# A change to a kernel

A Trainium2 kernel in Tile. Each change is traced through the code before it is run; then its result is given, and at the end why.

## The inputs

From the reference program:

~~~python
D_MODEL = 1024
BATCH = 1
SEQ = 256
DEPTH = 1
CTX_LEN = 256
GRID_W = 64
EPS = 1e-6
ML_WIDTH = D_MODEL // 2
ML_HEADS = 4
ML_HEAD_DIM = ML_WIDTH // ML_HEADS
ML_CHUNK = 128
GLA_WIDTH = D_MODEL - ML_WIDTH
GLA_HEADS = 4
GLA_DV = GLA_WIDTH // GLA_HEADS
GLA_KEY_WIDTH = GLA_WIDTH // 2
GLA_DK = GLA_KEY_WIDTH // GLA_HEADS
GLA_RANK = 16
GLA_TAU = 16.0
GLA_CHUNK = 64
CONV_W = 3
MIX_WIDTH = ML_WIDTH + GLA_WIDTH
PROJ_WIDTHS = (ML_WIDTH, ML_WIDTH, ML_WIDTH, ML_WIDTH, 4 * ML_HEADS,
               GLA_KEY_WIDTH, GLA_KEY_WIDTH, GLA_WIDTH, GLA_WIDTH, 2 * GLA_RANK)
P_TOTAL = sum(PROJ_WIDTHS)
PEER_HEADS = 8
PEER_NKEYS = 128
PEER_EXPERTS = PEER_NKEYS * PEER_NKEYS
PEER_TOPK = 16
PEER_QDIM = 256
PEER_BLOCK = 128
DEPTH_2 = 2
HEAD_DIM = 64
ROPE_THETA = 10000.0
ATTN_SCALE = HEAD_DIM ** -0.5
Q_BLOCK = 128
ATT_WIDTH = D_MODEL // 2
ATT_HEADS = ATT_WIDTH // HEAD_DIM
ATT_KV_HEADS = ATT_HEADS // 4
ATT_GROUP = ATT_HEADS // ATT_KV_HEADS
NA_WIDTH = D_MODEL // 4
def setup_inputs(seed=0):
    out = dict(first_inputs(seed))
    for name, value in second_inputs(seed + 1).items():
        if name != "x":
            out[name + "_2"] = value
    return out
def setup_inputs(seed=0):
    import zlib
    import numpy as np
    out = dict(_drawn_inputs(seed))
    spreads = {}
    factors = {'norm1_g': 7.104,
     'ml_norm_g': 28.588,
     'gla_alpha_b': 6.839,
     'gla_norm_g': 8.0,
     'norm2_g': 6.04,
     'norm_f_g': 2.727,
     'ctx_2': 3.488,
     'norm_gain_2': 8.0,
     'b_mod_2': 4.913,
     'att_q_gain_2': 8.0,
     'att_k_gain_2': 8.0,
     'pool_scale_2': 8.0,
     'na_q_gain_2': 8.0,
     'na_k_gain_2': 8.0,
     'na_rpb_2': 26.56}
    for name, (base, spread) in spreads.items():
        noise = np.random.default_rng([zlib.crc32(name.encode()), seed]).standard_normal(out[name].shape)
        drawn = base * np.exp(spread * noise) if base else spread * noise
        out[name] = jnp.asarray(drawn.astype(out[name].dtype))
    for name, factor in factors.items():
        out[name] = (out[name] * factor).astype(out[name].dtype)
    return out
~~~

## The kernel

This version passes the check below. Parts that the changes do not touch are left out, as marked.

~~~python
from contextlib import ExitStack
from itertools import islice
import numpy as np
import concourse.bass as bass
import concourse.tile as tile
# ... lines 6 to 11 stand in the diff
ALU = mybir.AluOpType
AX = mybir.AxisListType
PSUM = bass.MemoryType.PSUM
EPS = 1e-6
P = 128
T = 256
D = 1024
NEG = -1e30
PAIRS = [(a, b) for a in range(16) for b in range(16 // (a + 1))]
NC = len(PAIRS)
def cand_runs():
    runs, col, a = [], 0, 0
    while a < 16:
        nb = 16 // (a + 1)
        n = 1
        while a + n < 16 and 16 // (a + n + 1) == nb:
            n += 1
        runs.append((col, a, n, nb))
# ... lines 30 to 32 left out
class Builder:
    def __init__(self, tc, A, out, dbg=None, stop=None):
        self.tc, self.nc, self.A, self.out = tc, tc.nc, A, out
        self.dbg_t, self.stop, self.acc_tag = dbg or {}, stop, "acc"
        self.plan, self.ready1 = [], []
        self.pin = self.pin_in = lambda ins: ins
    def dbg(self, name, ap):
        if name in self.dbg_t:
            self.nc.gpsimd.dma_start(self.dbg_t[name], ap)
    def load(self, pool, shape, name, src=None, eng=None, dtype=F32, **kw):
        t = pool.tile(shape, dtype, name=name, **kw)
        (eng or self.nc.scalar).dma_start(t, self.A[name] if src is None else src)
        return t
    def rsqrt(self, pool, v, n, scale, tag, mul=1.0):
# ... lines 47 to 52 left out
    def split(self, src, low=None):
# ... lines 54 to 56 left out
        H = self.st.tile([P, 1024], F32R, name="wH", tag="wH", bufs=self.nsplit)
        L = self.st.tile([P, 1024], F32R, name="wL", tag="wL", bufs=self.nsplit)
# ... lines 59 to 61 left out
    def piece(self, src, low=None):
        if self.ready1:
            r = self.ready1.pop(0)
        else:
            r = self.split(src, low)
        if self.plan and not self.ready1:
            self.ready1.append(self.split(self.plan.pop(0)))
        for g, n in self.side:
            for _ in range(n):
                next(g, None)
        return r
    def stream(self, nsplit, nraw):
        self.nsplit, self.nraw, self.side = nsplit, nraw, []
        p = self.tc.tile_pool(name="stream", bufs=1, reuse_waits="tile")
        return p
    def finish(self):
        gens = [g for g, _ in self.side]
        self.side = []
# ... lines 80 to 85 left out
    def mm3(self, ps, a, b, start, stop):
        mm = self.nc.tensor.matmul
        mm(ps, a[0], b[1], start=start, stop=False)
        mm(ps, a[0], b[0], start=False, stop=False)
        mm(ps, a[1], b[0], start=False, stop=stop)
    def acc(self, shape=(P, 512), name="acc"):
        return self.pp.tile(list(shape), F32, name=name, tag=self.acc_tag, bufs=4)
    def ps(self, shape=(P, 512), name="ps"):
        return self.pp.tile(list(shape), F32, name=name, tag="ps", bufs=4)
    def run(self, gen):
        while True:
            try:
                next(gen)
            except StopIteration as e:
                return e.value
    def tok_gen(self, src, h, cols, n=512, low=None, order=None, hold=1):
        kk = 1024 // n
# ... lines 103 to 120 left out
    def T_gen(self, src, h, spans, n=512):
        kk = 1024 // n
# ... lines 123 to 135 left out
    def proj_T(self, *a, **k):
        return self.run(self.T_gen(*a, **k))
# ... lines 138 to 140 left out
        c = self.cp.tile([P, 8, n], F32, name=name + "P", tag="condP", bufs=1)
# ... lines 142 to 146 left out
        self.nc.scalar.activation(dst, src, AF.Tanh, scale=0.5)
# ... lines 148 to 169 left out
    def mod_pool(self, pool, nmod, nmraw):
        self.mp, self.nmod, self.nmraw = pool, nmod, nmraw
# ... lines 172 to 174 left out
        ps = self.ps((P, 4, 2), name="mcps")
# ... lines 176 to 178 left out
    def row(self, dst, cols):
        nc = self.nc
        d = self.mp.tile([P, 4, P], F32, name="modR", tag="mraw", bufs=self.nmraw)
        for b in range(4):
            nc.vector.tensor_scalar(d[:, b], self.ident, cols[:, b:b + 1], None, op0=ALU.mult)
        ps = self.ps(name="mrps")
        nc.tensor.matmul(ps, self.one.to_broadcast([P, P]), d.rearrange("p b f -> p (b f)"),
                         start=True, stop=True)
        nc.scalar.copy(dst, ps)
    def rms_unit(self, pool, x, xn=None, junk=None, ms=None):
        nc = self.nc
        if ms is not None:
            if xn is None:
                xn = pool.tile([P, 2, D], F32, name="nxn", tag="nxn", bufs=1)
            for tb in range(2):
                r = pool.tile([P, 1], F32, name="nr", tag="nr", bufs=2)
                nc.vector.scalar_tensor_tensor(r, ms[:, tb, 0:1], EPS, ms[:, tb, 1:2], op0=ALU.add, op1=ALU.add)
                nc.gpsimd.tensor_tensor(r, r, self.half[:, 0:1], op=ALU.pow)
                nc.vector.tensor_scalar(xn[:, tb, :512], x[:, tb, :512], r, None, op0=ALU.mult)
                nc.scalar.activation(xn[:, tb, 512:], x[:, tb, 512:], AF.Copy, scale=r)
            return xn
        ss = pool.tile([P, 2], F32, name="nss", tag="nss", bufs=2)
        if xn is None:
            xn = pool.tile([P, 2, D], F32, name="nxn", tag="nxn", bufs=1)
        junk = xn if junk is None else junk
        nc.scalar.activation(junk[:, 0], x[:, 0], AF.Square, accum_out=ss[:, 0:1])
        nc.vector.scalar_tensor_tensor(junk[:, 1], x[:, 1], 1.0, x[:, 1], op0=ALU.mult, op1=ALU.mult,
                                       accum_out=ss[:, 1:2])
        r = self.rsqrt(pool, ss, 2, 1.0 / D, "n")
        nc.vector.tensor_scalar(xn[:, 0], x[:, 0], r[:, 0:1], None, op0=ALU.mult)
        nc.scalar.activation(xn[:, 1], x[:, 1], AF.Copy, scale=r[:, 1:2])
        return xn
    def flips(self, xn):
        for kp in range(4):
            ps = self.ps((P, 2, T), name="nps")
            for tb in range(2):
                for kk in range(2):
                    k = 2 * kp + kk
                    self.nc.tensor.transpose(ps[:, kk, tb * P:(tb + 1) * P], xn[:, tb, k * P:(k + 1) * P],
                                             self.ident)
            yield kp, ps
    def affine(self, pool, src, k, A, B, h, c0):
        nc = self.nc
        d0, d1 = h[0][:, k, c0:c0 + T], h[1][:, k, c0:c0 + T]
        hf = pool.tile([P, T], F32, name="nhf", tag="nhf", bufs=3)
        nc.scalar.activation(d0, src, AF.Identity, scale=A(k), bias=B(k))
        nc.vector.tensor_scalar(hf, src, A(k), B(k), op0=ALU.mult, op1=ALU.add)
        (nc.gpsimd if k % 2 else nc.vector).tensor_sub(d1, hf, d0.bitcast(F32))
    def norm_gen(self, pool, xn, A, B, h):
        for kp, ps in self.flips(xn):
            for kk in range(2):
                self.affine(pool, ps[:, kk], 2 * kp + kk, A, B, h, 0)
            yield
    def build(self):
        with ExitStack() as es:
            pool = lambda name, bufs=1, **kw: es.enter_context(self.tc.tile_pool(name=name, bufs=bufs, **kw))
            self.cp = pool("const")
            self.xp = pool("x")
            self.pp = pool("psum", space=PSUM)
            with self.stream(3, 3) as self.st:
# ... lines 239 to 247 stand in the diff
        self.ident = self.load(cp, [P, P], "ident")
        self.sel2 = self.load(cp, [P, 2], "sel2")
        self.one = cp.tile([P, 1], F32, name="one")
        nc.gpsimd.memset(self.one, 1.0)
        self.bcol = self.load(cp, [P, 48], "b_cols")
        self.bcol2 = self.load(cp, [P, 2, 24], "b_cols_2")
# ... lines 254 to 260 stand in the diff
        es = ExitStack()
        pool = lambda name, s=es, **kw: s.enter_context(tc.tile_pool(name=name, bufs=1, reuse_waits="tile", **kw))
        with es:
            mx = self.mx = pool("mx")
            er = ExitStack()
            hp = pool("hp", er, side="right")
            h = [hp.tile([P, 8, 512], F32R, name=f"hT{i}") for i in range(2)]
            self.front(h)
            em = ExitStack()
            self.mod_pool(pool("mixmod", em, side="right"), 1, 2)
            self.g1 = self.gr = self.mo = self.gv = self.gkT = None
            eg = ExitStack()
            gla = self.gla(pool("gla", eg))
            self.side = [(self.later(), 1), (gla, 2)]
# ... lines 275 to 278 left out
            for _ in gla:
                pass
            eg.close()
# ... lines 282 to 304 left out
    def add_out(self, pool, src, h, x, g, dst=None, low=None, late=None, ms=None):
        nc = self.nc
        def add(c, out):
            cs = slice(c * 512, (c + 1) * 512)
            for tb in range(2):
# ... lines 310 to 312 left out
                if ms is not None:
                    nc.scalar.activation(t, x[:, tb, cs], AF.Square, scale=D ** -0.5,
                                         accum_out=ms[:, tb, c:c + 1])
                if dst is not None:
                    nc.sync.dma_start(dst[0, tb * P:(tb + 1) * P, cs], x[:, tb, cs])
        if late:
            gens = [self.tok_gen(src[c], h, [0, P], order=late[0]) for c in range(2)]
# ... lines 320 to 326 left out
    def front(self, h):
        nc, tc, A = self.nc, self.tc, self.A
        m1, m2 = (self.cp.tile([P, 2, 8, 2], F32, name=f"m{i}") for i in (1, 2))
        a1 = self.cp.tile([P, 8, 2], F32, name="a1")
        self.a2, self.m2 = self.cp.tile([P, 8], F32, name="a2"), m2
        with tc.tile_pool(name="np", bufs=1, side="right") as npool:
# ... lines 333 to 336 left out
            ctx = npool.tile([P, 2, D], F32, name="ctx")
            xT = npool.tile([P, 2, 8, T], F32, name="xT")
            n1g = self.load(self.cp, [P, 8], "norm1_g")
            def unit(i):
                two = lambda t: t.rearrange("p (a k) t -> p a (k t)", a=2)
                to, junk = (ctx, two(h[0][:, 0:4])) if i else (two(xT[:, 1]), None)
                for kp, ps in self.flips(self.rms_unit(npool, (self.x, ctx)[i], to, junk)):
                    (nc.scalar.copy if kp % 2 else nc.vector.tensor_copy)(xT[:, i, 2 * kp:2 * kp + 2], ps)
            def affine(c):
                k = slice(4 * c, 4 * c + 4)
                nc.vector.scalar_tensor_tensor(a1[:, k], m1[:, 1, k], 1.0,
                                               n1g[:, k, None].to_broadcast([P, 4, 2]),
                                               op0=ALU.add, op1=ALU.mult)
                for k in range(4 * c, 4 * c + 4):
                    for i in range(2):
                        self.affine(npool, xT[:, i, k], k, lambda k: a1[:, k, i:i + 1],
                                    lambda k: m1[:, 0, k, i:i + 1], h, i * T)
# ... lines 354 to 377 left out
        for _ in range(3):
# ... lines 379 to 392 left out
    def w_in(self, mx, h, first):
        nc, A = self.nc, self.A
        L, LC = (0, T), (0, 512)
# ... lines 396 to 450 left out
    def head_norm(self, pool, src, gain, tag, mul, sq=("hsq", 1)):
# ... lines 452 to 455 left out
        nc.vector.reduce_sum(ss, sq, axis=AX.X)
# ... lines 457 to 461 left out
        nc, tc, A = self.nc, self.tc, self.A
# ... lines 463 to 488 left out
        for _, x, t in todo:
# ... lines 490 to 492 left out
        for _, x, t in todo:
# ... lines 494 to 561 left out
        for tb in range(2):
# ... lines 563 to 590 left out
    def ml_scans(self, gp):
# ... lines 592 to 602 left out
        def scan(dst, src, op):
            lo, hi = slice(0, 32), slice(32, 64)
            o2, o5 = (lambda q, n: one[q].to_broadcast([32, n])), 512
# ... lines 606 to 617 left out
        for tb in range(4):
# ... lines 619 to 623 left out
    def mlstm(self, lp):
        nc, A = self.nc, self.A
# ... lines 626 to 629 left out
        for h in range(4):
# ... lines 631 to 640 left out
            for d in range(2):
# ... lines 642 to 661 left out
                E.append(e)
                yield
            for tb in range(2):
                o = self.acc((P, 2, P + 1), name="mlo")
                for d in range(2):
                    sbs = [2, 3] + ([0] if d == 0 and tb == 0 else [1] if d == 1 and tb == 1 else [0, 1])
                    for i, sb in enumerate(sbs):
# ... lines 669 to 671 left out
                nc.scalar.activation(dn, o[:, :, P:], AF.Abs)
                nc.vector.tensor_tensor(dn[:, :, 0], dn[:, :, 0], en[:, tb, h::32], op=ALU.max)
                nc.vector.reciprocal(dn, dn)
                hd = hml[:, tb, h]
                nc.vector.tensor_scalar(hd, o[:, 0, :P], dn[:, 0], None, op0=ALU.mult)
                nc.vector.scalar_tensor_tensor(hd, o[:, 1, :P], dn[:, 1], hd, op0=ALU.mult, op1=ALU.add)
        while self.mo is None:
            yield
        for tb in range(2):
            self.head_norm(lp, hml[:, tb], mg, "ml", 0.5)
# ... lines 682 to 688 stand in the diff
        vals, idx = t_([P, 8, 2, 16], "tkv"), t_([P, 8, 2, 16], "tki", U32)
        for r in range(16):
            v, ix, s = vals[:, r // 2, r % 2], idx[:, r // 2, r % 2], S[:, r]
            V.max(v[:, 0:8], s)
            V.max_index(ix[:, 0:8], v[:, 0:8], s)
            V.match_replace(s, v[:, 0:8], s, -3.0e38)
            V.max(v[:, 8:16], s)
            V.max_index(ix[:, 8:16], v[:, 8:16], s)
            yield
        xf = t_([P, 8, 2, 16], "tkf")
        V.tensor_copy(xf, idx)
        V.tensor_scalar(xf[:, :, 0], xf[:, :, 0], 128.0, None, op0=ALU.mult)
        yield
        cand, ec = t_([P, 8, NC], "tkc"), t_([P, 8, NC], "tke")
        for dst, src in ((cand, vals), (ec, xf)):
            for col, a0, n, nb in cand_runs():
                V.tensor_tensor(dst[:, :, col:col + n * nb].rearrange("p h (a b) -> p h a b", b=nb),
                                src[:, :, 0, a0:a0 + n, None].to_broadcast([P, 8, n, nb]),
                                src[:, :, 1, None, :nb].to_broadcast([P, 8, n, nb]), op=ALU.add)
            yield
        bv, bi, bf = t_([P, 8, 16], "tkbv"), t_([P, 8, 16], "tkbi", U32), t_([P, 8, 16], "tkbf")
        for h in range(8):
            V.max(bv[:, h, 0:8], cand[:, h])
            V.max_index(bi[:, h, 0:8], bv[:, h, 0:8], cand[:, h])
            V.match_replace(cand[:, h], bv[:, h, 0:8], cand[:, h], -3.0e38)
            V.max(bv[:, h, 8:16], cand[:, h])
            V.max_index(bi[:, h, 8:16], bv[:, h, 8:16], cand[:, h])
            if h % 2:
                yield
        V.tensor_copy(bf, bi)
        e = t_([P, 8, 16], "tkes")
        for h in range(8):
            oh = t_([P, 16, NC], "tkoh", bufs=2)
            V.tensor_tensor(oh, self.iota[:, None, :NC].to_broadcast([P, 16, NC]),
                            bf[:, h, :, None].to_broadcast([P, 16, NC]), op=ALU.is_equal)
            yield
            V.tensor_tensor(oh, oh, ec[:, h, None, :].to_broadcast([P, 16, NC]), op=ALU.mult)
            yield
# ... lines 727 to 740 stand in the diff
        V.reduce_sum(sm[:, :, 0], g, axis=X)
        V.reciprocal(sm, sm)
        V.tensor_tensor(g, g, sm.to_broadcast([P, 8, 16]), op=ALU.mult)
        yield
# ... lines 745 to 781 stand in the diff
                with tc.tile_pool(name="qk", bufs=1, reuse_waits="tile") as qk:
# ... lines 783 to 789 stand in the diff
                            ps = self.ps((P, 4, P), name="scps")
                            for b in range(4):
# ... lines 792 to 909 stand in the diff
    def mod2(self, l, c, dst):
        return self.mod_gen(self.cd2, self.A["w_mod_2"][l, c],
                            lambda m: self.mod_cols(dst, m, self.bcol2[:, l, 4 * c:4 * c + 4]))
    def scale2(self, l):
        self.nc.vector.scalar_tensor_tensor(self.a[l], self.mcols[l][:, 1], 1.0,
# ... lines 915 to 928 stand in the diff
            yield
            for g, cols in zip(self.gates[0] + self.gates[1], (gc[0][:, b, 0], gc[0][:, b, 1], gc[1][:, b, 0])):
                self.row(g[:, d], cols)
                yield
    def open2(self):
        nc = self.nc
        bp = self.bp = self.es2.enter_context(
            self.tc.tile_pool(name="b2", bufs=1, side="right", reuse_waits="tile"))
        self.g2 = [bp.tile([P, 512], F32, name="g2row", tag="gated", bufs=2) for _ in range(2)]
        self.gates = [[bp.tile([P, D], F32, name=f"gate{l}{i}") for i in range(2 - l)] for l in range(2)]
        self.gain2 = self.load(bp, [P, 2, 8], "norm_gain_2")
        self.rope = self.load(bp, [P, 2, 2, 64], "rope")
        self.a = [bp.tile([P, 8, 2], F32, name=f"b2a{l}") for l in range(2)]
        for l in range(2):
            self.scale2(l)
        return bp
    def pool2(self, es, name, side="left"):
        return es.enter_context(self.tc.tile_pool(name=name, bufs=1, side=side, reuse_waits="tile"))
    def first_norm(self, pool, out):
        nc, x = self.nc, self.x
        row = self.load(pool, [P, D], "normf", src=self.A["normf"].to_broadcast([P, D]))
        xn = pool.tile([P, 2, D], F32, name="fxn")
        ss = [pool.tile([P, 2], F32, name=f"fss{i}") for i in range(2)]
        for tb in range(2):
# ... lines 953 to 960 left out
        r1 = self.rsqrt(pool, ss[0], 2, 1.0 / D, "f")
# ... lines 962 to 980 left out
    def context(self):
        A, R = self.A, "right"
        pool = lambda es, name: self.pool2(es, name, R)
        k0 = pool(self.es2, "kc0")
        self.Kc = [self.keys2(k0)]
        ctx = k0.tile([P, 2, D], F32, name="ctx_2")
        ms = k0.tile([P, 2, 2], F32, name="ctx_ms")
        load = lambda: self.nc.scalar.dma_start(ctx, A["ctx_2"])
        def norm(l, e, h):
            p = pool(e, "cn")
            self.rms_unit(p, ctx, ctx, h[1].rearrange("p (a k) t -> p a (k t)", a=2), ms if l else None)
            yield
            yield from self.norm2(l, 1, p, ctx, h)
        def parts(es, name):
            p = pool(es, name)
            return p, [p.tile([P, 8, T], F32R, name=f"{name}{i}") for i in range(2)]
        load()
        with ExitStack() as ec:
            cp, cat = parts(ec, "ccat")
            with ExitStack() as eq:
                Q = self.queries2(pool(eq, "cq"))
                with ExitStack() as eh:
                    _, h = parts(eh, "ch")
                    with ExitStack() as e:
                        yield from norm(0, e, h)
                    load()
# ... lines 1007 to 1020 stand in the diff
                _, h = parts(eh, "ch2")
# ... lines 1022 to 1029 stand in the diff
                qp = self.pool2(es, "xq")
                K, Q, cat = self.keys2(qp), self.queries2(qp), []
                hp = self.pool2(es, "xh")
                h = [hp.tile([P, 8, T], F32R, name=f"xh{i}") for i in range(2)]
                with ExitStack() as e:
# ... lines 1035 to 1057 stand in the diff
                self.run(self.project(l, 0, self.pool2(et, "xt"), h, K, Q, attend))
                self.run(self.add_out(self.bp, A["w_out_2"][l], cat, self.x, self.gates[l][0],
                                      self.out if l else None, late=((0, 1, 2, 3), 3), ms=None if l else self.ms))
            self.dbg(f"xl{l}", self.x)
    def project(self, l, i, lt, h, K, Q, after=None):
        nc, A = self.nc, self.A
        W = A["w_in_2"][l]
        k, nk, av, nv = K
        if i == 0:
            self.plan = [W[c][j] for c in range(3) for j in range(4)] + [A["w_nv_2"][l][j] for j in range(2)]
            self.plan += [A["w_gate_2"][l, c][j] for c in range(4) for j in range(2)]
            self.plan += [A["w_out_2"][l][c][j] for js in ((0, 1, 2), (3,)) for c in range(2) for j in js]
            self.plan.pop(0)
        n = 6 - 2 * i
        gr = self.load(lt, [P, n, 64], "gains", src=A["gains"][l:l + 1, :n].to_broadcast([P, n, 64]))
# ... lines 1073 to 1077 left out
        def unit(out, *parts):
# ... lines 1079 to 1081 left out
            at = [(c0, nh, mul, n * sum(p[1] for p in parts[:j])) for j, (c0, nh, mul) in enumerate(parts)]
# ... lines 1083 to 1097 left out
            return lt.tile([P, nh * P], F32, name="kk", tag=f"kk{nh}", bufs=2 - i)
# ... lines 1099 to 1102 left out
        def rotate(v, nh, j, tb, to=None):
# ... lines 1104 to 1117 left out
        def place(v, nh, j, tb, to=None):
# ... lines 1119 to 1141 left out
        def keys(out):
# ... lines 1143 to 1146 left out
            kk = {}
# ... lines 1148 to 1173 left out
        def na_queries(out):
            for tb in range(2):
                nc.scalar.copy(bz[:, tb], out[tb][:, T:])
            R = yield from unit(out, (0, 4, 0.125))
# ... lines 1178 to 1181 left out
                    yield
                put_q(R[tb][:, :T], 4, nqs, tb * P)
                yield
            if i == 0:
                self.pools(lt, bz)
                yield
        def gates(c, out):
            for b, o in enumerate(out):
# ... lines 1190 to 1196 stand in the diff
        yield from then(keys((yield from self.tok_gen(W[0], h, two))))
        if Q is not None:
            qs, nqs, bz, ag, bn = Q
            yield from then(queries((yield from self.tok_gen(W[1], h, two))))
            yield from then(na_queries((yield from self.tok_gen(W[2], h, two))))
        yield from then(na_values((yield from self.tok_gen(A["w_nv_2"][l], h, two, n=T))))
        if i == 0:
            self.finish()
            att = after()
        for c in range(4 if Q is not None else 0):
            if i == 0:
                self.side = [(att, (2, 2, 4, 1)[c])]
            yield from (gates(c, (yield from self.T_gen(A["w_gate_2"][l, c], h, [(0, T)] * 2, n=T))))
        if i == 0:
            self.finish()
    def pools(self, pool, bz):
        nc = self.nc
        band = self.load(pool, [P, 2, 4, T], "band")
        pp = self.ps((P, 2, T), name="poolps")
        for g in range(4):
            r0 = 64 * (g % 2)
# ... lines 1218 to 1221 left out
    def attend(self, l, side, Q, Ks, cat, la=None):
        nc, A = self.nc, self.A
# ... lines 1224 to 1226 left out
        def put(k, o, gate, scale=0.5):
# ... lines 1228 to 1238 left out
        bias = None
        ea = ExitStack()
        tmp = self.bp if nb == 4 else self.pool2(ea, "lt", side)
        def pool_out():
            py = self.ps((P, 2, T), name="poolps2")
            for g in range(4):
                r0 = 64 * (g % 2)
# ... lines 1246 to 1249 left out
        def scores(q, ks, bi):
# ... lines 1251 to 1257 left out
            st = tmp.tile([P, 3], F32, name="smst", tag="smst", bufs=4)
            nc.vector.tensor_reduce(st[:, 0:1], ps, axis=AX.X, op=ALU.max, negate=True)
            p = tmp.tile([P, n], F32, name="smp", tag="smp", bufs=3)
# ... lines 1261 to 1276 left out
        def att_out(tb):
            c0 = tb * P
# ... lines 1279 to 1289 left out
        for tb in range(2):
# ... lines 1291 to 1294 left out
        for tb in range(2):
            for hd in range(4):
                hp, j = hd // 2, hd % 2
# ... lines 1298 to 1300 left out
        PT, S = [None, None], {}
        for t in range(len(todo) + 2):
            if t == 0:
# ... lines 1304 to 1307 left out
                if nb == 4:
                    bias = self.load(la, [P, 2, 4, T], "na_bias", src=A["na_bias"][l])
# ... lines 1310 to 1325 left out
def _pieces(w, n=512):
    m, kk = w.shape[1] // n, 1024 // n
# ... lines 1328 to 1331 left out
def lay(i):
# ... lines 1333 to 1347 left out
    r["b_cols_2"] = np.ascontiguousarray(i["b_mod_2"].reshape(2, 24, P).transpose(2, 0, 1))
# ... lines 1349 to 1361 left out
    r["w_gk"] = _pieces(np.concatenate([w[:, 2320:2576], w[:, 2064:2320]], 1))[0]
    for nm, c in (("w_mk", 512), ("w_mq", 0), ("w_gv", 2576), ("w_mv", 1024), ("w_mo", 1536), ("w_gr", 3088)):
        r[nm] = _pieces(w[:, c:c + 512])[0]
    r["conv_w"] = np.ascontiguousarray(i["ml_conv_w"][0].reshape(3, 8, P).transpose(2, 1, 0))
    r["alpha_b"] = np.ascontiguousarray(i["gla_alpha_b"][0].reshape(2, 2, P).transpose(2, 0, 1))
    r["gla_g"], r["ml_g"] = i["gla_norm_g"].reshape(1, 512), i["ml_norm_g"].reshape(1, 512)
    s, t = np.arange(P)[:, None], np.arange(P)[None, :]
# ... lines 1369 to 1374 stand in the diff
    r["u"] = np.ascontiguousarray(i["peer_u"][0].reshape(P, P, 8, P).transpose(0, 3, 2, 1)).reshape(P, P, 1024)
    r["v"] = i["peer_v"][0].reshape(P, P, 1024)
    r["normf"] = i["norm_f_g"].reshape(1, D)
    r["ctx_2"] = tok(i["ctx_2"])
    r["w_mod_2"] = np.stack([_pieces(w) for w in i["w_mod_2"]])
    r["norm_gain_2"] = np.ascontiguousarray(i["norm_gain_2"].reshape(2, 8, P).transpose(2, 0, 1))
    W = i["w_in_2"]
    off = dict(zip(("aq", "ak", "av", "ag", "bz", "bg", "nq", "nk", "nv", "ng"),
                   np.cumsum([0, 512, 128, 128, 512, 256, 256, 256, 256, 256])))
    col = lambda l, nm, n: W[l][:, off[nm]:off[nm] + n]
    perm = np.arange(512).reshape(2, 4, 64).transpose(1, 0, 2).reshape(-1)
# ... lines 1386 to 1392 left out
    sw = np.arange(64).reshape(2, 2, 16)[:, ::-1].reshape(-1)
    qg, kg = i["att_q_gain_2"], i["att_k_gain_2"]
# ... lines 1395 to 1404 left out
    row, cl = t // 64, t % 64
    c0 = np.clip(cl - 8, 0, 48)
# ... lines 1407 to 1410 left out
    at = np.where(inside, dr * 31 + dc, 465)
# ... lines 1412 to 1422 left out
def kernel(**inputs):
# ... lines 1424 to 1427 left out
    arrays, A = {}, {}
    for name, a in arrs.items():
        a = np.ascontiguousarray(a)
        arrays[f"in_{name}_dram"] = a
        A[name] = nc.dram_tensor(f"in_{name}_dram", a.shape, mybir.dt.from_np(a.dtype), kind="ExternalInput").ap()
# ... lines 1433 to 1437 left out
~~~

## The check

Each version is built for the chip and then run in the instruction-level simulator with its race detector on. The run must end, and the outputs must be finite and agree with the reference within bounds. A version can fail by a data race, a semaphore race, a deadlock, NaN or inf, wrong values, a read of memory that it has not written, or a refusal by the build. The simulator fills memory that was never written with NaN and refuses most reads of bytes that still belong to an earlier tile. Tile gives a tile its slot at its first write; tiles of one tag take their slots in the order in which the code first writes them, while other ready work may be reordered; a deadlock over slots is found when the kernel is built.

## Change 1, to the kernel above

~~~diff
--- before.py
+++ after.py
@@ -6,6 +6,7 @@
 from concourse import mybir
 F32 = mybir.dt.float32
 F32R = mybir.dt.float32r
+BF16 = mybir.dt.bfloat16
 I32 = mybir.dt.int32
 U32 = mybir.dt.uint32
 AF = mybir.ActivationFunctionType
@@ -239,9 +240,11 @@
                 self.mixers()
             if self.stop == "mix":
                 return
+            self.es2 = es.enter_context(ExitStack())
+            with self.stream(3, 3) as self.st:
+                out = self.peer()
             with self.stream(3, 4) as self.st:
-                self.es2 = es.enter_context(ExitStack())
-                self.block2(*self.peer())
+                self.block2(out)
                 self.es2.close()
     def consts(self):
         cp, nc = self.cp, self.nc
@@ -254,7 +257,7 @@
         self.ms = cp.tile([P, 2, 2], F32, name="ms")
         self.half = cp.tile([P, 16], F32, name="half")
         nc.gpsimd.memset(self.half, -0.5)
-        self.bp, self.summed, self.ready, self.Kc = None, False, False, []
+        self.bp, self.Kc = None, []
         self.mcols = [cp.tile([P, 2, 8, 2], F32, name=f"mc{l}") for l in range(2)]
     def mixers(self):
         nc, tc, A = self.nc, self.tc, self.A
@@ -682,7 +685,7 @@
             f = hml[:, tb].rearrange("p h d -> p (h d)")
             nc.vector.scalar_tensor_tensor(self.mo[:, tb], self.mo[:, tb], 1.0, f, op0=ALU.add, op1=ALU.mult)
             yield
-    def topk(self, pool, tb, S, sel):
+    def topk(self, pool, tb, S, sel, at, far):
         nc = self.nc
         V, X = nc.vector, AX.X
         t_ = lambda shape, name, dt=F32, bufs=1: pool.tile(shape, dt, name=name, tag=name, bufs=bufs)
@@ -727,14 +730,15 @@
             V.reduce_sum(e[:, h], oh, axis=X)
             yield
         ei, ri = t_([P, P], "tkei", I32), t_([P, 3, P], "tkr")
+        V.tensor_copy(ri[:, 2], e.rearrange("p h k -> p (h k)"))
         ej = t_([P, P], "tkej", I32)
         V.tensor_copy(ei, e.rearrange("p h k -> p (h k)"))
         V.tensor_scalar(ej, ei, 7, None, op0=ALU.logical_shift_right)
         V.tensor_copy(ri[:, 0], ej)
         V.tensor_scalar(ej, ei, 127, None, op0=ALU.bitwise_and)
-        V.tensor_copy(ri[:, 1], ej)
+        V.tensor_copy(far[:, tb], ej)
         yield
-        g = ri[:, 2].rearrange("p (h k) -> p h k", h=8)
+        g = ri[:, 1].rearrange("p (h k) -> p h k", h=8)
         sm = t_([P, 8, 1], "tksm")
         V.tensor_tensor(g, bv, bv[:, :, 0:1].to_broadcast([P, 8, 16]), op=ALU.subtract)
         nc.scalar.activation(g, g, AF.Exp)
@@ -745,37 +749,52 @@
         ps = self.ps((P, 3, P), name="tkps")
         for i in range(3):
             nc.tensor.transpose(ps[:, i], ri[:, i], self.ident)
-        V.tensor_copy(sel[:, :, tb * P:(tb + 1) * P], ps)
+        V.tensor_copy(sel[:, :, tb * P:(tb + 1) * P], ps[:, 0:2])
+        V.tensor_copy(at[:, tb * P:(tb + 1) * P], ps[:, 2])
     def peer(self):
         nc, tc, A = self.nc, self.tc, self.A
+        R0 = 72
         with ExitStack() as es:
             pool = lambda name, s=es, **kw: s.enter_context(
                 tc.tile_pool(name=name, bufs=1, reuse_waits="tile", **kw))
+            pe = pool("peer")
+            self.iota = self.load(pe, [P, P], "iota", src=A["iota"].to_broadcast([P, P]))
+            place = self.load(pe, [P, 1], "place")
+            identb = pe.tile([P, P], BF16, name="identb")
+            nc.vector.tensor_copy(identb, self.ident)
+            sel = pe.tile([P, 2, T], F32, name="sel")
+            at = pe.tile([P, T], U32, name="at")
+            far = pe.tile([P, 2, P], BF16, name="far")
+            hp = pool("h2")
+            hv = lambda name, dt: hp.tile([P, 1024], dt, name=name, tag="hv", bufs=4)
+            h2 = [[hv(f"h2T{i}{j}", F32R).rearrange("p (k t) -> p k t", t=T) for j in range(2)]
+                  for i in range(2)]
             ea = ExitStack()
-            pe = pool("peer", ea, side="right")
-            self.iota = self.load(pe, [P, P], "iota", src=A["iota"].to_broadcast([P, P]))
-            sel = pe.tile([P, 3, T], F32, name="sel")
-            ata = pool("ATa", ea, side="right").tile([P, 64, T], F32, name="ATa")
-            eh = ExitStack()
-            hp = pool("h2", eh, side="right")
-            h2 = [hp.tile([P, 8, T], F32R, name=f"h2T{i}") for i in range(2)]
+            acts = [pool("ATa", ea, side="right").tile([P, T, R0], F32, name="ATa")]
             with tc.tile_pool(name="np2", bufs=1, reuse_waits="tile") as npool:
-                self.run(self.norm_gen(npool, self.rms_unit(npool, self.x, ms=self.ms), lambda k: self.a2[:, k:k + 1],
-                                       lambda k: self.m2[:, 0, k, 0:1], h2))
-            def u_tile(i1, at, done=0):
-                H, L = self.piece(A["u"][i1], low=nc.gpsimd if i1 < 64 and i1 % 2 else None)
+                xn = self.rms_unit(npool, self.x, ms=self.ms)
+                for kp, ps in self.flips(xn):
+                    for kk in range(2):
+                        k = 2 * kp + kk
+                        self.affine(npool, ps[:, kk], k % 4, lambda _: self.a2[:, k:k + 1],
+                                    lambda _: self.m2[:, 0, k, 0:1], (h2[0][k // 4], h2[1][k // 4]), 0)
+            def h2_gen(src, c0):
+                out = [self.acc((P, T)) for _ in range(4)]
+                for j in range(4):
+                    H, L = self.piece(src[j])
+                    for b, o in enumerate(out):
+                        for k in range(2):
+                            kg, s = 2 * j + k, k * 512 + b * P
+                            self.mm3(o, (H[:, s:s + P], L[:, s:s + P]),
+                                     (h2[0][kg // 4][:, kg % 4], h2[1][kg // 4][:, kg % 4]), kg == 0, kg == 7)
+                return out
+            def u_tile(i1):
+                H, L = self.piece(A["u"][i1])
                 ps = self.acc((P, T), name="ups")
                 for k in range(8):
                     self.mm3(ps, (H[:, k * P:(k + 1) * P], L[:, k * P:(k + 1) * P]),
-                             (h2[0][:, k], h2[1][:, k]), k == 0, k == 7)
-                if done:
-                    t = op.tile([P, T], F32, name="uact", tag="uact")
-                    nc.scalar.activation(t, ps, AF.Gelu)
-                    nc.gpsimd.tensor_tensor(at[:, :done], at[:, :done], t[:, :done], op=ALU.mult)
-                    if done < T:
-                        nc.gpsimd.tensor_copy(at[:, done:], t[:, done:])
-                else:
-                    nc.scalar.activation(at, ps, AF.Gelu)
+                             (h2[0][k // 4][:, k % 4], h2[1][k // 4][:, k % 4]), k == 0, k == 7)
+                nc.scalar.copy(acts[0][:, :, i1] if i1 < R0 else acts[1][:, :, i1 - R0], ps)
             with ExitStack() as et:
                 tk = pool("tk", et)
                 S = [tk.tile([P, 16, P], F32, name=f"S{tb}") for tb in range(2)]
@@ -783,7 +802,7 @@
                     keys = self.load(qk, [P, 16, P], "keys")
                     qT = qk.tile([P, 16, T], F32, name="pqT")
                     for c in range(4):
-                        o = self.proj_T(A["peer_wq"][c], h2, [(0, T)] * 4)
+                        o = h2_gen(A["peer_wq"][c], 0)
                         for b in range(4):
                             (nc.scalar.copy if b % 2 else nc.vector.tensor_copy)(qT[:, 4 * c + b], o[b])
                         for tb in range(2):
@@ -792,118 +811,110 @@
                                 nc.tensor.matmul(ps[:, b], qT[:, 4 * c + b, tb * P:(tb + 1) * P],
                                                  keys[:, 4 * c + b], start=True, stop=True)
                             nc.scalar.copy(S[tb][:, 4 * c:4 * c + 4], ps)
-                gens = [self.topk(tk, tb, S[tb], sel) for tb in range(2)]
+                gens = [self.topk(tk, tb, S[tb], sel, at, far) for tb in range(2)]
                 def both():
                     for g in gens:
                         yield from g
                 self.mod_pool(pool("tkm", et), 1, 4)
                 it = both()
-                for i1 in range(64):
+                for i1 in range(R0):
                     if i1 == 4:
                         self.pin_in = self.tc.keep_in_program_order
-                    if i1 == 20:
                         self.cd2 = self.cond("cond2", 32)
-                        mods = self.cols2(0)
-                    u_tile(i1, ata[:, i1])
-                    for _ in range(2):
+                        mods = self.mods2()
+                    u_tile(i1)
+                    for _ in range(1 + i1 % 2):
                         next(it, None)
-                    if i1 >= 30 and i1 % 2 == 0:
+                    if i1 >= 4:
                         next(mods, None)
                 self.pin_in = lambda ins: ins
                 self.run(it)
                 self.run(mods)
-            eb, eb1 = ExitStack(), ExitStack()
-            atb1 = pool("ATb1", eb1).tile([P, 48, T], F32, name="ATb1")
-            atb0 = pool("ATb0", eb).tile([P, 16, T], F32, name="ATb0")
-            row = lambda i: ata[:, i] if i < 64 else atb0[:, i - 64] if i < 80 else atb1[:, i - 80]
-            self.dbg("sel", sel)
-            op = pool("oh", eh)
-            neg = op.tile([P, T], F32, name="nsel")
-            nc.vector.tensor_scalar(neg, sel[:, 2], -1.0, None, op0=ALU.mult)
-            def picks(tg):
-                r = []
-                for i in range(4):
-                    t = 4 * tg + i
-                    o1 = op.tile([P, P], F32, name="oh1", tag="oh1", bufs=6)
-                    o2 = op.tile([P, P], F32, name="oh2", tag="oh2", bufs=6)
-                    (nc.vector if i == 0 else nc.gpsimd).tensor_scalar(
-                        o2, self.iota, sel[:, 1, t:t + 1], None, op0=ALU.is_equal)
-                    if i % 2:
-                        nc.scalar.activation(o1, self.iota, AF.Abs, bias=sel[:, 0, t:t + 1], scale=-1.0)
-                        nc.scalar.activation(o1, o1, AF.Relu, bias=sel[:, 2, t:t + 1], scale=neg[:, t:t + 1])
-                    else:
-                        nc.vector.tensor_scalar(o1, self.iota, sel[:, 0, t:t + 1], sel[:, 2, t:t + 1],
-                                                op0=ALU.is_equal, op1=ALU.mult)
-                    r.append((o2, o1))
-                return r
-            def weigh(tg, ps, n):
-                ts = slice(4 * tg, 4 * tg + 4)
-                for at, c0, c1 in ((ata, 0, 64), (atb0, 64, 80), (atb1, 80, 128)):
-                    m = min(max(64 + n, c0), c1)
-                    for r0, r1 in ((c0, m), (m, c1)):
-                        if r1 == r0:
-                            continue
-                        v, g = at[:, r0 - c0:r1 - c0, ts], ps[:, :, r0:r1].rearrange("p t i -> p i t")
-                        if r0 == m:
-                            nc.scalar.copy(v, g)
-                        else:
-                            nc.vector.tensor_tensor(v, v, g, op=ALU.mult)
-            sels, prods, done = [], [], 0
-            for step in range(66):
-                if step < 64:
-                    sels.append(picks(step))
-                    u_tile(64 + step, row(64 + step), 4 * done)
-                if 0 < step < 65:
-                    ps = self.ps((P, 4, P), name="Gps")
-                    for i, (o2, o1) in enumerate(sels.pop(0)):
-                        nc.tensor.matmul(ps[:, i], o2, o1, start=True, stop=True)
-                    prods.append(ps)
-                if step > 1:
-                    weigh(done, prods.pop(0), min(step + 1, 64))
-                    done += 1
-            eh.close()
-            mods, ctx = self.mods2(), self.context()
-            e1, e2 = ExitStack(), ExitStack()
-            vp = pool("vw", e1)
-            self.mod_pool(pool("vmod", e1), 1, 4)
+            zp = pool("zv")
+            eb = ExitStack()
+            acts.append(pool("ATb", eb).tile([P, T, P - R0], F32, name="ATb"))
+            for i1 in range(R0, P):
+                u_tile(i1)
+            toks = [(b // 32, [32 * g + b % 32 for g in range(4)]) for b in range(64)]
+            act = zp.tile([P, T], F32, name="act")
+            junk = zp.tile([P, P], F32, name="junk")
+            rows = A["v"].rearrange("a b d -> (a b) d")
+            def extract():
+                for tb, ts in toks:
+                    ps = self.ps((P, 4, P), name="farps")
+                    for i, t in enumerate(ts):
+                        nc.tensor.matmul(ps[:, i], identb[:, t:t + 1].to_broadcast([P, P]), far[:, tb],
+                                         start=True, stop=True)
+                    oh = zp.tile([P, 4, P], F32, name="oh", tag="oh", bufs=2)
+                    nc.vector.tensor_scalar(oh, ps, place, None, op0=ALU.is_equal)
+                    yield
+                    pm = self.ps((P, 4, P), name="pmps")
+                    for i, t in enumerate(ts):
+                        for a, r0, r1 in ((acts[0], 0, R0), (acts[1], R0, P)):
+                            nc.tensor.matmul(pm[:, i, r0:r1], oh[:, i], a[:, tb * P + t], start=True, stop=True)
+                    for i, t in enumerate(ts):
+                        c = tb * P + t
+                        nc.vector.scalar_tensor_tensor(junk, self.iota, sel[:, 0, c:c + 1], pm[:, i],
+                                                       op0=ALU.is_equal, op1=ALU.mult, accum_out=act[:, c:c + 1])
+                    yield
+            def weights(b0, n):
+                tb, q = b0 // 32, b0 % 32
+                v = lambda t: t.rearrange("p (g b) -> p b g", g=4)[:, q:q + n]
+                ts = slice(tb * P, (tb + 1) * P)
+                w = zp.tile([P, 8, 4], F32, name="w", tag="w", bufs=2)[:, :n]
+                nc.scalar.activation(w, v(act[:, ts]), AF.Gelu)
+                nc.vector.tensor_tensor(w, w, v(sel[:, 1, ts]), op=ALU.mult)
+                m = zp.tile([P, 8, 32], F32, name="zm", tag="zm", bufs=1)[:, :n]
+                nc.vector.tensor_tensor(m, self.iota[:, None, 0:32].to_broadcast([P, n, 32]),
+                                        self.iota[:, q:q + n, None].to_broadcast([P, n, 32]), op=ALU.is_equal)
+                Z = zp.tile([P, 8, 4, 32], F32, name="Z", tag="Z", bufs=2)[:, :n]
+                nc.vector.tensor_tensor(Z, m[:, :, None, :].to_broadcast([P, n, 4, 32]),
+                                        w[:, :, :, None].to_broadcast([P, n, 4, 32]), op=ALU.mult)
+                return Z
             out = [self.acc(name="vacc") for _ in range(4)]
             self.acc_tag = "ps"
-            last = []
-            for i1 in range(128):
-                if i1 == 64:
-                    next(mods)
-                    e1.close()
-                    ea.close()
-                    vp = self.open2()
-                    self.mod_pool(pool("vmod2", e2, side="right"), 2, 4)
-                if i1 == 80:
-                    for _ in mods:
-                        pass
-                    e2.close()
-                    eb.close()
-                WH, WL = (lambda t: (t[:, :T], t[:, T:]))(vp.tile([P, 512], F32R, name="W", tag="smp", bufs=3))
-                nc.scalar.copy(WH, row(i1))
-                nc.gpsimd.tensor_sub(WL, row(i1), WH.bitcast(F32))
-                last.append((i1, WH, WL, self.piece(A["v"][i1])))
-                if 125 <= i1 < 127:
-                    continue
-                for tb in range(2):
-                    for i, WH, WL, (H, L) in last:
-                        for dh in range(2):
-                            c = slice(tb * P, (tb + 1) * P)
-                            d = slice(dh * 512, (dh + 1) * 512)
-                            self.mm3(out[2 * tb + dh], (WH[:, c], WL[:, c]), (H[:, d], L[:, d]),
-                                     i == 0, i == 127)
-                last = []
-                if i1 >= 80:
-                    for _ in range(2):
-                        next(ctx)
-                elif i1 < 64 and i1 % 2 or i1 >= 64:
-                    for _ in range(1):
-                        next(mods, None)
-            self.summed = True
-            eb1.close()
-            return out, ctx
+            ex, ctx = extract(), None
+            chunks = [(0, 2), (2, 6)] + [(8 * i, 8) for i in range(1, 8)]
+            done = 0
+            e2 = ExitStack()
+            for b0, n in chunks:
+                while done < 2 * (b0 + n) and next(ex, True) is None:
+                    done += 1
+                Z = weights(b0, n)
+                for b in range(b0, b0 + n):
+                    tb, ts = toks[b]
+                    V = []
+                    for t in ts:
+                        c = tb * P + t
+                        v = hv("vrow", F32) if ctx is None else gx.tile([P, 1024], F32, name="vrow", tag="gx", bufs=8)
+                        nc.gpsimd.indirect_dma_start(
+                            v, None, rows, bass.IndirectOffsetOnAxis(ap=at[:, c:c + 1], axis=0))
+                        V.append(v)
+                    for dh in range(2):
+                        for g, v in enumerate(V):
+                            nc.tensor.matmul(out[2 * tb + dh][32 * g:32 * g + 32], Z[:, b - b0, g],
+                                             v[:, dh * 512:(dh + 1) * 512], start=b % 32 == 0, stop=b % 32 == 31,
+                                             tile_position=(0, 32 * g))
+                    if ctx is None:
+                        for _ in range(6):
+                            if next(ex, True) is None:
+                                done += 1
+                        if done == 128:
+                            next(ex, None)
+                            eb.close()
+                            ea.close()
+                            gx = pool("gx", e2)
+                            self.mod_pool(gx, 2, 4)
+                            rows2 = self.rows2()
+                            self.open2()
+                            self.run(rows2)
+                            ctx = self.context()
+                    else:
+                        for _ in range(3):
+                            next(ctx, None)
+            self.run(ctx)
+            e2.close()
+            return out
     def cols2(self, l):
         for c in range(4):
             yield from self.mod2(l, c, self.mcols[l][:, c // 2, c % 2 * 4:c % 2 * 4 + 4])
@@ -915,14 +926,14 @@
                                             self.gain2[:, l, :, None].to_broadcast([P, 8, 2]),
                                             op0=ALU.add, op1=ALU.mult)
     def mods2(self):
-        yield from self.cols2(1)
-        gc = [self.cp.tile([P, 8, n], F32, name=f"gc{j}") for j, n in enumerate((2, 1))]
+        for l in range(2):
+            yield from self.cols2(l)
+        self.gc = [self.cp.tile([P, 8, n], F32, name=f"gc{j}") for j, n in enumerate((2, 1))]
         for c in range(2):
-            b = slice(4 * c, 4 * c + 4)
-            yield from self.mod2(0, 4 + c, gc[0][:, b])
-            yield from self.mod2(1, 4 + c, gc[1][:, b])
-        while self.bp is None:
-            yield
+            for l in range(2):
+                yield from self.mod2(l, 4 + c, self.gc[l][:, 4 * c:4 * c + 4])
+    def rows2(self):
+        gc = self.gc
         for c in range(2):
             b, d = slice(4 * c, 4 * c + 4), slice(512 * c, 512 * (c + 1))
             self.row(self.g2[c], self.g2c[:, b, 0])
@@ -1007,14 +1018,9 @@
                     with ExitStack() as e:
                         yield from self.project(0, 1, pool(e, "ct"), h, self.Kc[0], Q)
                 yield from self.attend(0, R, Q, [self.Kc[0]], cat)
-            while not self.summed:
-                yield
             yield from self.add_out(pool(ec, "co"), A["w_out_2"][0], cat, ctx, self.gates[0][1],
                                     low=self.nc.gpsimd, ms=ms)
         self.Kc.append(self.keys2(pool(self.es2, "kc1")))
-        while not self.ready:
-            yield
-        self.acc_tag = "acc"
         with ExitStack() as ep:
             pp = pool(ep, "ct2")
             with ExitStack() as eh:
@@ -1022,8 +1028,7 @@
                 with ExitStack() as e:
                     yield from norm(1, e, h)
                 yield from self.project(1, 1, pp, h, self.Kc[1], None)
-            yield "rest"
-    def block2(self, out, ctx):
+    def block2(self, out):
         A = self.A
         for l in range(2):
             with ExitStack() as es:
@@ -1035,23 +1040,16 @@
                     p = self.pool2(e, "xn")
                     if l == 0:
                         xn, r1 = self.first_norm(p, out)
-                        while len(self.Kc) < 2:
-                            next(ctx)
                         for tb in range(2):
                             self.nc.scalar.activation(self.x[:, tb], self.x[:, tb], AF.Copy,
                                                       scale=r1[:, tb:tb + 1])
                     else:
                         xn = self.rms_unit(p, self.x, ms=self.ms)
-                        self.ready = True
-                        while next(ctx) != "rest":
-                            pass
                     self.acc_tag = "acc"
                     self.run(self.norm2(l, 0, p, xn, h))
                 et = ExitStack()
                 def attend():
                     et.close()
-                    if l:
-                        self.run(ctx)
                     la, cp = self.pool2(es, "la"), self.pool2(es, "xcat")
                     cat.extend(cp.tile([P, 8, T], F32R, name=f"xcat{i}") for i in range(2))
                     return self.attend(l, "left", Q, [K, self.Kc[l]], cat, la)
@@ -1190,7 +1188,7 @@
                 self.silu2((ag, bn)[c // 2][:, 2 * (c % 2) + b], o, o)
             yield
         def then(gen):
-            if i and l == 0:
+            if i:
                 yield from gen
             else:
                 self.side.append((gen, 1))
@@ -1369,6 +1367,7 @@
     r["ml_mask"] = np.stack([(s <= t), (s >= t)], 1).astype(f)
     r["gla_mask"] = np.stack([(s <= t) & (s // 64 == t // 64), (s >= t) & (s // 64 == t // 64)], 1).astype(f)
     r["w_out"] = _pieces(i["w_out"][0])
+    r["place"] = np.arange(P, dtype=f).reshape(P, 1)
     r["iota"] = np.arange(P, dtype=f).reshape(1, P)
     r["peer_wq"] = _pieces(i["peer_wq"][0])
     r["keys"] = np.ascontiguousarray(i["peer_keys"][0].reshape(16, P, P).transpose(2, 0, 1))
~~~

### Trace

1. Diff in order.
   - `BF16` is added. `build` opens `stream(3, 3)` for `peer` and a later `stream(3, 4)` for `block2`. `summed`/`ready` go away.
   - `topk` gains `at` (U32) and `far` (BF16). `ri` now holds i1, gate and full index.
   - `peer`: pools `pe`, `hp` (tag `hv`, 4 slots), right-side `ATa` [P,256,72], `zp`, and `ATb` [P,256,56]. `u_tile` stores pre-activations.
   - Dense V products become one-hot extraction, `indirect_dma_start` gathers and `tile_position` matmuls. The context generator now runs wholly inside `peer`.
   - `mods2` is split into `mods2` and `rows2`. `context` and `block2` lose their handshakes. `then` tests `if i`. `place` is a new input.

2. `topk` names. `ri[:, 2]` is written from `e`, `ri[:, 0]` from the shift, and `g = ri[:, 1]` by the softmax, so all three are written before the transposes. `sel` takes `ps[:, 0:2]` and `at` takes `ps[:, 2]`. Indices up to 16383 are exact in fp32. `far` holds 0..127, exact in bf16. Both halves of `sel`, `at` and `far` are written by `self.run(it)` before `extract` starts.

3. Norm and projection. For k = 0, 3, 7, `affine` receives `k % 4` = 0, 3, 3 and the views `h2[i][k // 4]`, [P,4,256]. The lambdas ignore their argument and read the loop's `k` at once. `h2_gen` covers `kg` 0..7 with offsets `k * 512 + b * P`, and start/stop fall on 0 and 7. Four `acc` tiles fit the four slots.

4. Is extraction algebra right? `identb[:, t]` broadcast against `far[:, tb]` gives, on every partition, token t's 128 second indices. Equality with `place` gives oh[i2, slot]. `pm[slot, i1]` is then the sum over i2 of oh times act[i2, t, i1], split at columns 72 and 128. Each `start=True` there stands alone, so clearing a bank's bits costs nothing. `self.iota == sel[:, 0, c]` picks i1, and `accum_out` fills `act[:, c]`. One PSUM input is read, as VectorE allows. This closes.

5. Trip count of `ex`: 64 blocks, two yields each, 128 in all.
   - Chunk (0,2) needs 4; after b=0 and b=1 `done` is 16. Chunk (2,6) needs 16, then reaches 52 at b=7. Chunk 8 needs 32.
   - b=19 gives 124; b=20 gives 128. `next(ex, True)` then returns True and is not counted.
   - `done == 128` closes `ATb` and `ATa` after their last reads. Later `weights` calls read only `act`, `sel` and `iota`.

6. Accumulation. `toks[b]` is (b//32, 32g + b%32). Z column `q + b - b0` lands at PSUM row 32g + b%32, the right token. For each quadrant g, `start` holds at b = 0 or 32 and `stop` at 31 or 63. The Trainium skill's PSUM page says a first matmul clears only the quadrants it writes, and column tiles may share a bank, so the four open groups do not clear each other. Whether fp32 at `tile_position=(0, 32 * g)` has a further builder rule, the Trainium skill does not say.

7. `hv` slots: four `h2T` tiles take them; `vrow` is the fifth onward, first written after the last `u_tile` in code. Tile holds each gather until the old tile's readers release. From b=21 `gx` with 8 slots is used. Gathers follow the writes of `at` by a tracked dependency.

8. Context inside `peer`. `rows2` is made before `open2` but its body runs afterwards, so `self.gates` exists. `self.gc` was made by the finished `mods2`. The four `vacc` tiles hold `acc`, so context uses `ps`, as its layer-0 part did before. With `if i:` the layer-1 context work is no longer queued on `side`. `acc_tag` stays `ps` until `block2` resets it after `first_norm`.

9. Pool nesting: left is const, x, stream, peer, h2, zp, ATb; right is ATa. `eb.close()` and `ea.close()` each take the top of their side. `es2` pools are on the right, so closing the first stream on the left does not cross them.

10. Does the set alive during the second `u_tile` loop fit? Bytes per partition:
    - ATa 256·72·4 = 73,728; ATb 256·56·4 = 57,344; together 131,072.
    - hv 4·4,096 = 16,384.
    - pe: iota 512, place 32, identb 256, sel 2,048, at 1,024, far 512 = 4,384.
    - stream: wH 12,288, wL 12,288, raw 3·4,096 = 12,288 (its tile line is left out; a [P,1024] fp32 source is assumed) = 36,864.
    - x 8,192.
    - zp: act 1,024, junk 512, oh 2·2,048, w 2·128, zm 1,024, Z 2·4,096 = 15,104.
    
    These make 212,000.

11. Const tiles on printed lines, `condP` apart: ident 512, sel2 32, one 32, bcol 192, bcol2 192, half 64, ms 32, mcols 256, m1/m2 256, a1 64, a2 32, n1g 32, gc 96 = 1,792. The total is 213,792, before `condP` and the conditioning columns. The Trainium skill's SBUF page gives 224 KiB minus 16 KiB of descriptor scratch, about 208 KiB = 212,992. That is over by 800 bytes or more.

12. Does the same sum admit the passing version? Its corresponding peak: pe 3,584, ata 65,536, h2 16,384, x 8,192, stream 40,960, ATb 65,536, oh pool 1,024 + 6,144 + 1,024 = 8,192; 208,384, plus 1,792 const, 210,176. That fits, so the accounting is consistent. The new version adds 3,616 bytes: the saved raw buffer does not pay for zp's 15,104. Do zp's tiles avoid the overlap with ATb? zp is opened before ATb and outlives it, and `Z` and `oh` are written while both acts are read, so no.

13. A later place: after `ea.close()` the left holds gx (32,768 plus mod buffers) beside zp and hp, leaving roughly 88 KB for b2 and the context pools. Their tile lines are partly left out, so no total can be formed.

14. Weighing. The arithmetic, trip counts, accumulation and orderings close on printed lines. The fault met first would be space when the build places the pools, with a margin of under a few KiB and resting on the unprinted raw tile and the exact scratch size. The forecast is a refusal by the build for lack of SBUF; if the true limit is a little higher, the riskiest remaining access, the `hv` gathers over `h2T`, is closed by the tag's release waits and the version would pass.

Verdict before the run: the build refuses it (chance of passing: 42 in 100).

### Result

The version was refused by the build.

~~~text
ValueError: Not enough space for pool "ATb" with 56 kb per partition, max_allocated=0 in MemoryType.SB. There was 53.84375 kb per partition left
  Pool allocated at kernel.py:758
  line 1434, in kernel: Builder(tc, A, out).build()
  line 234, in build: with ExitStack() as es:
~~~

## Trying a fix

Steps 10 and 11 found this: `ATb` needs 56 KB, 53.84375 remain, so 2,208 bytes are missing. One `Z` buffer returns 4,096. The `gx` rows (32 KB) likely repeat the slip beside the context pools; the four idle `hv` slots can serve.

~~~diff
--- before.py
+++ after.py
@@ -868,5 +868,5 @@
                 nc.vector.tensor_tensor(m, self.iota[:, None, 0:32].to_broadcast([P, n, 32]),
                                         self.iota[:, q:q + n, None].to_broadcast([P, n, 32]), op=ALU.is_equal)
-                Z = zp.tile([P, 8, 4, 32], F32, name="Z", tag="Z", bufs=2)[:, :n]
+                Z = zp.tile([P, 8, 4, 32], F32, name="Z", tag="Z", bufs=1)[:, :n]
                 nc.vector.tensor_tensor(Z, m[:, :, None, :].to_broadcast([P, n, 4, 32]),
                                         w[:, :, :, None].to_broadcast([P, n, 4, 32]), op=ALU.mult)
@@ -887,5 +887,5 @@
                     for t in ts:
                         c = tb * P + t
-                        v = hv("vrow", F32) if ctx is None else gx.tile([P, 1024], F32, name="vrow", tag="gx", bufs=8)
+                        v = hv("vrow", F32)
                         nc.gpsimd.indirect_dma_start(
                             v, None, rows, bass.IndirectOffsetOnAxis(ap=at[:, c:c + 1], axis=0))
~~~

`ATb` then fits with 1,888 bytes to spare. Each `Z` is written after the previous chunk's matmuls in code, and a block needs exactly four `hv` slots, so neither smaller count deadlocks. Dropping the `gx` rows leaves about 122 KB for `b2` and the context, against about 109 KB before the change. What remains is risk the refusal hid: the fp32 matmuls at `tile_position`, the indirect gathers, and the context's pools, whose tiles are partly unprinted. Chance of passing: 57 in 100.

The patched version passed the check.

The run confirms that the space now suffices; the patched version was not run on a chip. The patch cures the fault for the check. It gives up the second `Z` buffer and the eight `gx` slots, so fewer blocks and gathered rows can be in flight. The `gx` hunk rests on a guess at left-out context tiles and was not tested alone. The `gx` pool and `mod_pool(gx, 2, 4)` stay, and the patched version needs no mending there to pass.

## Why change 1 failed

The rule is that pools open together must fit side by side in the 208 KiB per partition that the Trainium skill's SBUF page leaves usable. `zp` is open before `ATb` and outlives it, so its 15,104 bytes count in full beside both activation pools. Before the change, the one-hot pool at this point took 8,192 bytes, and the whole set stayed under the limit.

On a chip. The build refuses this version, so no program exists and nothing reaches a chip.

The trace in hindsight. The forecast was right, by the right cause. Steps 10 and 11 decided it, and their shortage of "800 bytes or more" holds. The tiles counted there sum to 213,792 bytes, so the message puts about 1,200 more outside them, likely `condP` and tiles on left-out lines. Step 12's comparison also holds: with those about 1,200 added, the earlier kernel's 210,176 still stays under about 208 KiB.

The patched version keeps the fp32 matmuls at `tile_position`, so its pass answers step 6's question for this check. It takes its rows from `hv` instead of `gx`, so step 13's total for the version with eight `gx` slots stays open.

To carry over. When a change replaces working tiles next to buffers that nearly fill SBUF, add up in bytes the pools open together at each point where one is placed, multiplying each tag by its `bufs`; the largest of these sums must fit. If the printed tiles alone come within a few KiB of 208 KiB, the sum does not settle the case until the unprinted tiles are added: the earlier kernel's 210,176 counted bytes leave about 2,700, and it fits.
